# A change to a kernel

A Trainium2 kernel in raw Bass. Each change is traced through the code before it is run; then its result is given, and at the end why.

## The inputs

From the reference program:

~~~python
D_MODEL = 1024
BATCH = 1
SEQ = 256
DEPTH = 2
N_MEM = 256
EPS = 1e-6
A_WIDTH = 512
CONV_WIDTH = 3
POOL_WINDOWS = (2, 4, 8, 16)
POOL_GROUP = 128
B_WIDTH = 512
C_HEADS = 8
C_LATENT = 128
C_HEAD_DIM = 64
IDX_HEADS = 8
IDX_DIM = 64
DSA_TOPK_MAX = 256
Q_BLOCK = 128
REL_BUCKETS = 32
REL_MAX_DIST = 128
D_HEADS = 4
D_KEY = 128
D_VAL = 128
CHUNK = 64
X_HEADS = 4
X_HEAD_DIM = 256
N_KEYS = 128
N_EXPERTS = 16384
PEER_HEADS = 8
PEER_QDIM = 256
PEER_HALF = 128
PEER_TOPK = 16
PEER_BLOCK = 128
EVEN_SPLITS = (512, 512, 512, 512)
ODD_SPLITS = (1024, 128, 512, 64, 8, 512, 512, 512, 512)
EVEN_IN = 2048
ODD_IN = 3784
MIX_WIDTH = 1024
BLOCK = 128
MLA_HEADS = 8
MLA_Q_LORA = 256
MLA_KV_LORA = 128
MLA_NOPE = 64
MLA_ROPE = 32
MLA_V = 64
ROPE_BASE = 10000.0
DIL_HEADS = 8
DIL_HEAD_DIM = 64
DIL_PATTERNS = ((128, 1), (512, 4), (2048, 16))
SWA_Q_HEADS = 16
SWA_KV_HEADS = 2
SWA_HEAD_DIM = 64
SWA_WINDOW = 128
D_FF = -(-8 * D_MODEL // (3 * 256)) * 256
N_ODD = DEPTH // 2
def setup_inputs(seed=0):
    out = dict(first_inputs(seed))
    for name, value in second_inputs(seed + 1).items():
        if name != "x":
            out[name + "_2"] = value
    return out
def setup_inputs(seed=0):
    import zlib
    import numpy as np
    out = dict(_drawn_inputs(seed))
    spreads = {}
    factors = {'even_pool_scale': 2.901,
     'odd_kv_norm': 8.0,
     'odd_hg_norm': 6.684,
     'mem_norm': 5.988,
     'xattn_norm': 7.456,
     'peer_norm': 4.487,
     'e_q_norm_2': 7.498,
     'e_kv_norm_2': 4.002,
     'ffn_norm_2': 2.745,
     'o_sinks_2': 3.558}
    for name, (base, spread) in spreads.items():
        noise = np.random.default_rng([zlib.crc32(name.encode()), seed]).standard_normal(out[name].shape)
        drawn = base * np.exp(spread * noise) if base else spread * noise
        out[name] = __import__('jax').numpy.asarray(drawn.astype(out[name].dtype))
    for name, factor in factors.items():
        out[name] = (out[name] * factor).astype(out[name].dtype)
    return out
~~~

## The kernel

This version passes the check below. Parts that the changes do not touch are left out, as marked.

~~~python
from contextlib import ExitStack
import concourse.bass as bass
from concourse import mybir
import numpy as np
P = 128
T = 256
NT = T // P
D = 1024
DC = D // P
EPS = 1e-6
BLK = 1024
# ... lines 12 to 17 stand in the diff
N_KEYS = 128
KTOP = 16
# ... lines 20 to 36 left out
    VOFF[_name] = _n
    _n += _w
# ... lines 39 to 45 stand in the diff
         ("final2", DC, "final_norm_2", 0)]
NORM_NO = {n[0]: i for i, n in enumerate(NORMS)}
ADDS = {"mix0": "even_out", "x0": "x0o", "peer0": None, "mix1": "odd_out", "x1": "x1o", "peer1": None,
        "mix2": "e_out", "ffn0": "ffn0d", "mix3": "o_out", "ffn1": "ffn1d"}
def attention_items(kind):
# ... lines 51 to 56 stand in the diff
        groups.append((key, reader))
    def lin(name, n, reader, per=1):
        for m in range(n):
            g((name, m), reader)
            for b in range(per):
                blocks.append(((name, m, b), (name, m)))
    def att(kind, reader):
# ... lines 64 to 71 left out
        for tt in range(NT):
            for half in range(2):
                g((kind, "OT", tt, half), "both")
    def norm(name):
        g(("norm", name), "act")
# ... lines 77 to 82 stand in the diff
            for kp in range(4):
                blocks.append(((x + "v", hh, kp), (x + "v", hh, NT - 1)))
    def cross(l):
# ... lines 86 to 92 stand in the diff
    def peer(l):
        p = f"peer{l}"
        norm(p)
# ... lines 96 to 108 left out
            g((p + "G", q), "act")
        for n in range(N_KEYS):
# ... lines 111 to 119 stand in the diff
    lin("even_out", 8, "dve")
    cross(0)
# ... lines 122 to 194 left out
def build_stacks(nc, x, mem, vecs, cst, w_stream, iw_w, sinks, rel_bias, c_cnt, c_neg, c_masks, c_bucket,
                 c_rope, c_dil, c_swa, out):
    groups, blocks = plan_groups()
    NO = {key: n for n, (key, _) in enumerate(groups)}
    BNO = {key: n for n, (key, _) in enumerate(blocks)}
    reader = ["dve" if r == "both" else r for _, r in groups]
    both_no = {key: n for n, key in enumerate(key for key, r in groups if r == "both")}
    assert len(NO) == len(groups) and len(BNO) == len(blocks)
    seen, rank = {"act": 0, "dve": 0}, []
# ... lines 204 to 209 stand in the diff
        def sem(name):
            return ctx.enter_context(nc.semaphore(name))
        def stage(*wanted):
            with ExitStack() as scope:
                held = [scope.enter_context(nc.sbuf_tensor(name, [P] + list(shape), dt)) for name, shape, dt in wanted]
                return [t[tuple([slice(None)] * (len(w[1]) + 1))] for t, w in zip(held, wanted)]
        AR = 32768 - DC * T
# ... lines 217 to 227 stand in the diff
                ("ev_pv", [4, 272], F32), ("ev_u", [4, 256], F32), ("ev_c", [4, 256], F32), ("ev_b", [4, 256], F32),
                ("ev_cu", [4, 258], F32), ("ev_z", [4, 256], F32), ("ev_s0", [4, 272], F32), ("ev_s1", [4, 272], F32),
# ... lines 230 to 235 left out
        pr_qH, pr_qL, pr_s, pr_w, pr_v, pr_i, pr_if, pr_c, pr_cw, pr_eq, pr_m, x1_k, x1_v = stage(
            ("pr_qH", [16, 256], F32R), ("pr_qL", [16, 256], F32R), ("pr_s", [2, 16, 128], F32),
            ("pr_w", [16, 128], F32), ("pr_v", [2, 16, 16], F32), ("pr_i", [2, 16, 16], F32),
            ("pr_if", [2, 16, 16], F32), ("pr_c", [8, 256], F32), ("pr_cw", [8, 256], F32), ("pr_eq", [2048], F32),
# ... lines 240 to 254 stand in the diff
        hg_QL, hg_KL, hg_k = [hg_QL0, hg_QL1], [hg_KL0, hg_KL1], od_hf
        hg_o = hg_A.rearrange("p (a b) -> p a b", a=4)
        ml_cq, ml_ckv, ml_kr, ml_qB, ml_kB, ml_vB, ml_nf, ml_nH, ml_nL, ml_q, ml_k, ml_vA, ml_rope, ml_t, ml_neg, \
            ml_dil = stage(
                ("ml_cq", [2, 256], F32), ("ml_ckv", [256], F32), ("ml_kr", [2, 256], F32), ("ml_qB", [4, 256], F32),
                ("ml_kB", [4, 256], F32), ("ml_vB", [2, 512], F32), ("ml_nf", [3, 256], F32),
                ("ml_nH", [3, 256], F32R), ("ml_nL", [3, 256], F32R), ("ml_q", [8, 256], F32),
                ("ml_k", [8, 256], F32), ("ml_vA", [2, 512], F32), ("ml_rope", [2, 256], F32),
                ("ml_t", [2, 256], F32), ("ml_neg", [2, 256], F32), ("ml_dil", [16, 256], F32))
        sw_q, sw_k, sw_v, sw_bias = stage(("sw_q", [8, 256], F32), ("sw_k", [256], F32), ("sw_v", [2, 128], F32),
                                          ("sw_bias", [32, 256], F32))
        ff_s, ff_f, ff_aH, ff_aL = stage(("ff_s", [2, 256], F32), ("ff_f", [2, 256], F32),
                                         ("ff_aH", [FC, 256], F32R), ("ff_aL", [FC, 256], F32R))
        sb("arena", [P, 32768])
        (sq,) = stage(("sq", [DC, T], F32))
        (onehot,) = stage(("onehot", [16, P], F32))
        gact, wf, wgtH, wgtL = stage(("gact", [2, T], F32), ("wf", [2, T], F32), ("wgtH", [2, T], F32R),
# ... lines 272 to 278 left out
        vec = sb("vec", [P, NVEC])
        con = sb("con", [P, NCST])
        iww = sb("iww", [P, DC, 8])
        snk = sb("snk", [P, 16])
        rb = sb("rb", [32, 8])
# ... lines 284 to 291 stand in the diff
        x1v_dram = nc.dram_tensor("x1v_parked", [P, 2, 1024], F32, kind="Internal").ap()
        FULL = slice(None)
        hn, memn, pr_q, wgt = (hnH, hnL), (memH, memL), (pr_qH, pr_qL), (wgtH, wgtL)
        ident, ones, iota = con[:, 0:128], con[:, 128:256], con[:, 256:384]
# ... lines 296 to 302 left out
        group_done = sem("group_done")
        read_by = {"act": sem("read_by_act"), "dve": sem("read_by_dve")}
        bank_high = sem("bank_high")
        slot_in = [sem(f"slot_in{i}") for i in range(SLOTS)]
        w_high, w_low = sem("w_high"), sem("w_low")
        v_done = sem("v_done")
# ... lines 309 to 316 stand in the diff
        zero_done, ev_y, pooled = sem("zero_done"), sem("ev_y"), sem("pooled")
        att_logits, att_probs = sem("att_logits"), sem("att_probs")
        tops, exps, picks = sem("tops"), sem("exps"), sem("picks")
        onehots, weighted, wgt_high, wgt_low = [sem(n) for n in ("onehots", "weighted", "wgt_high", "wgt_low")]
        rows_out = sem("relb_rows_out")
        lb_max, lb_exp = sem("lb_max"), sem("lb_exp")
        hg_sig, hg_ln, hg_diff, hg_exp, hg_prod = [sem(n) for n in ("hg_sig", "hg_ln", "hg_diff", "hg_exp", "hg_prod")]
        ho_sq_s, silu_s, hg_y = sem("ho_squares"), sem("hg_silu"), sem("hg_y")
        ckv_sq_s, ckvn_s, rel_used = sem("ckv_sq"), sem("ckvn"), sem("rel_used")
        cq_sq_s, mla_n, mla_qk, ff_low = sem("cq_sq"), sem("mla_normed"), sem("mla_qk"), sem("ff_low")
        eps_set = sem("eps_set")
        out_done = sem("out_done")
# ... lines 329 to 350 left out
        def feed(eng, n):
            if id(eng) not in fed:
                return
            nxt, split = fed[id(eng)]
            while nxt < len(blocks) and (nxt < NBUF or last_read(nxt - NBUF) < n):
                split(eng, nxt)
                nxt += 1
            fed[id(eng)][0] = nxt
        def read_of(eng, key):
            n = NO[key]
            feed(eng, n)
            eng.wait_ge(read_by[reader[n]], rank[n])
# ... lines 363 to 369 stand in the diff
            _b += len(attention_items(kind))
            _q += 0 if kind in ("x0", "x1") else len(attention_items(kind))
# ... lines 372 to 384 left out
        ATT_V = {"x0": 256, "x1": 256, "dsa": 128, "mla": 64, "swa": 64}
        def probs_done(eng, kind, j):
            if kind in ("x0", "x1"):
                read_of(eng, (kind, "S", j))
            else:
                feed(eng, NO[(kind, "S", j)])
                eng.wait_ge(att_probs, probs_base[kind] + j + 1)
        def added(eng, name, c=DC - 1):
# ... lines 393 to 395 left out
            else:
                read_of(eng, (ADDS[name], c))
        block = ctx.enter_context(nc.Block())
        @block.sync
# ... lines 400 to 405 stand in the diff
                for slot in range(SLOTS):
                    sp.wait_ge(w_low, i * (2 * SLOTS) + (2 * slot + 2 - 2 * SLOTS))
                    sp.dma_start(ring[:, slot, :].unsqueeze(1), w_stream[bass.ds(i * SLOTS + slot, 1)].rearrange(
                        "a p n -> p a n")).then_inc(slot_in[slot], 16)
            for c in range(0, DC, 2):
                sp.wait_ge(hn_done, DC * NORM_NO["final2"] + c + 2)
                sp.dma_start(out[:, c:c + 2, :], sq[:, c:c + 2, :]).then_inc(out_done, 16)
            sp.wait_ge(out_done, 16 * DC // 2)
# ... lines 414 to 421 stand in the diff
            pool.memset(eps[:, :], EPS).then_inc(eps_set, 1)
# ... lines 423 to 449 left out
            for tt in range(NT):
                src = bass.AP(tensor=relb_dram.tensor, offset=T - 1 - tt * P, ap=[[8 * 512 - 1, P], [512, 8], [1, T]])
# ... lines 452 to 459 left out
            pool.dma_start(ml_neg, c_neg).then_inc(ml_in, 16)
            pool.dma_start(ml_rope, c_rope).then_inc(ml_in, 16)
            pool.dma_start(ml_dil, c_dil).then_inc(ml_in, 16)
            added(pool, "ffn0")
            pool.dma_start(sw_bias, c_swa).then_inc(sw_in, 16)
        @block.tensor
        def _(pe):
            at = [0]
            stands = [0]
            def bank(key):
# ... lines 470 to 478 stand in the diff
                    stands[0] = b + 1
                    pe.wait_ge(w_low, b + 1)
                return wH[:, b % NBUF, :], wL[:, b % NBUF, :]
            def product(dst, left, right, start, stop):
                (lh, ll), (rh, rl) = left, right
                pe.matmul(dst, lh, rh, start=start, stop=False, skip_group_check=True)
                pe.matmul(dst, lh, rl, start=False, stop=False, skip_group_check=True)
                return pe.matmul(dst, ll, rh, start=False, stop=stop, skip_group_check=True)
            def both(pair, *ix):
                return pair[0][ix], pair[1][ix]
            def norm(name, parts, ready, base):
                ps = bank(name)
                for c, part in enumerate(parts):
                    pe.wait_ge(ready, base + c + 1)
                    last = pe.matmul(ps[:, 0:T], ones, part, start=(c == 0), stop=(c == len(parts) - 1))
                last.then_inc(group_done, 1)
            def rms(name):
                i = NORM_NO[name]
                norm(("norm", name), [sq[:, c, :] for c in range(DC)], sq_done, DC * i)
            def normed(name, c):
                pe.wait_ge(hn_done, DC * NORM_NO[name] + c + 1)
            def lin(name, ms, src, nk=DC, per=1, width=P, rows=T, first=None):
                for m in ms:
                    ps = bank((name, m))
                    for k in range(nk):
                        blk = w((name, m, k // 8))
                        if first is not None and m == ms[0]:
                            first(k)
                        last = product(ps[0:width, 0:T], both(blk, FULL, slice(k % 8 * width, (k % 8 + 1) * width)),
                                       both(src, FULL, k), k == 0, k == nk - 1)
                    last.then_inc(group_done, 1)
# ... lines 510 to 518 left out
            def attention(kind, q_of, k_of, v_of):
                items = attention_items(kind)
                base = att_base[kind]
                hv = ATT_V[kind]
                for i in range(len(items) + ATT_LAG_O):
                    if i < len(items):
                        hd, tt = items[i]
                        span = att_span(kind, tt)
# ... lines 527 to 531 left out
                        last.then_inc(group_done, 1)
                    j = i - ATT_LAG_PT
                    if 0 <= j < len(items):
                        hd, tt = items[j]
# ... lines 536 to 542 stand in the diff
                        hd, tt = items[j]
                        ps = bank((kind, "O", j))
# ... lines 545 to 551 stand in the diff
                for tt in range(NT):
                    for half in range(2):
                        ps = bank((kind, "OT", tt, half))
                        for c in range(4):
                            cc = half * 4 + c
                            last = pe.transpose(ps[:, c * P:(c + 1) * P], att_O[:, tt, cc * P:(cc + 1) * P], ident)
                        last.then_inc(group_done, 1)
# ... lines 559 to 564 stand in the diff
                x = f"x{l}"
# ... lines 566 to 572 stand in the diff
                read_of(pe, (x + "q", 7))
# ... lines 574 to 578 left out
            def peer(l):
                p = f"peer{l}"
                rms(p)
                for b in range(2):
                    lin(p + "q", range(8 * b, 8 * b + 8), hn, first=(lambda k: normed(p, k)) if b == 0 else None)
                    read_of(pe, (p + "q", 8 * b + 7))
                    for tt in range(NT):
                        for f in range(2):
# ... lines 587 to 592 left out
                            last.then_inc(group_done, 1)
                if l == 0:
                    keys_values(1)
                for tt in range(NT):
# ... lines 597 to 600 left out
                    last.then_inc(group_done, 1)
                n0 = NO[(p + "G", 0)]
                assert at[0] == n0
                def tokens(i):
# ... lines 605 to 617 stand in the diff
                with pe.Fori(1, T // 16) as i:
                    tokens(i)
                at[0] += T // 4
                u0, b0 = NO[(p + "U", 0)], BNO[(p + "u", 0)]
# ... lines 622 to 634 stand in the diff
                    pe.wait_ge(wgt_low, i * 4 + (l * N_KEYS + j + 1))
                    pe.wait_ge(w_low, i * 8 + (b0 + 2 * j + 2))
                    blk = both((wH, wL), FULL, (b0 + 2 * j + 1) % NBUF)
# ... lines 638 to 653 left out
            def ffn(l):
                f = f"ffn{l}"
                rms(f)
                for m in range(FC):
                    for s in range(2):
                        ps = bank((f + "gu", m, s))
                        blk = w((f + "gu", m, s))
                        for k in range(DC):
                            if m == 0 and s == 0:
                                normed(f, k)
                            last = product(ps[:, 0:T], both(blk, FULL, slice(k * P, (k + 1) * P)), both(hn, FULL, k),
                                           k == 0, k == DC - 1)
# ... lines 666 to 675 stand in the diff
                product(ps[:, 0:T], both(w(("pool",)), FULL, slice(j * P, (j + 1) * P)),
                        both((poolH, poolL), FULL, j), True, True).then_inc(group_done, 1)
            read_of(pe, ("pool", 3))
            pe.wait_ge(ev_y, 4)
            lin("even_out", range(8), (ycatH, ycatL))
            cross(0)
            peer(0)
# ... lines 683 to 688 stand in the diff
                    for part in hn:
                        last = pe.matmul(ps[:, 0:8], part[:, k, tt * P:(tt + 1) * P].bitcast(F32), iww[:, k, :],
                                         start=(k == 0 and part is hn[0]), stop=(k == DC - 1 and part is hn[1]))
                last.then_inc(group_done, 1)
# ... lines 693 to 697 left out
            last.then_inc(group_done, 1)
# ... lines 699 to 756 left out
            for m in range(13):
                lin("mla_in", [m], hn, width=96 if m in n96 else P,
                    first=(lambda k: normed("mix2", k)) if m == 0 else None)
# ... lines 760 to 763 left out
            for b in range(4):
                for e in range(2):
                    for s in range(2):
                        ps = bank(("uq", 2 * b + e, s))
                        blk = w(("uq", b))
# ... lines 769 to 804 left out
        def _(act):
            links, reads, splits = [0], [0], [0]
            fed[id(act)] = [0, split_high]
            def link(ins):
                links[0] += 1
                ins.then_inc(chain_a, 1)
                act.wait_ge(chain_a, links[0])
# ... lines 812 to 815 left out
            def root(key, n):
                ps = take(key)
                act.activation(root_sb[:, :], ps[:, 0:T], ACT.Sqrt, bias=eps[:, :],
                               scale=1.0 / n).then_inc(read_by["act"], 1)
            def high(dst, src, key=None):
# ... lines 821 to 825 left out
                act.activation(dst, src, ACT.Copy).then_inc(highs, 1)
            def high_of(key, dst, scale=1.0, src=lambda ps: ps[:, 0:T]):
                ps = filled(act, key)
                act.activation(dst, src(ps), ACT.Copy, scale=scale).then_inc(bank_high, 1)
# ... lines 830 to 836 stand in the diff
                    elif name == "mix0":
                        act.wait_ge(x_in, 16)
                    elif name == "mix2":
                        act.wait_ge(hn_done, DC * NORM_NO["final"] + c + 1)
                    else:
                        adds = {"final": "peer1", "final2": "ffn1"}.get(name)
                        order = list(ADDS)
                        added(act, adds or order[order.index(name) - 1], c)
                    if i and c == 0:
                        act.wait_ge(hn_done, DC * i)
                    act.activation(sq[:, c, :], src[:, c, :], ACT.Square).then_inc(sq_done, 1)
                root(("norm", name), D)
                if name not in ("final", "final2"):
                    for c in range(DC):
                        high((memH if name == "mem" else hnH)[:, c, :], sq[:, c, :])
            def copy(key, dst, rows=P, cols=T):
                ps = take(key)
                act.activation(dst, ps[0:rows, 0:cols], ACT.Copy).then_inc(read_by["act"], 1)
            def attention(kind):
                items = attention_items(kind)
                base = att_base[kind]
                for i in range(len(items) + ATT_LAG_O):
                    if i < len(items):
                        hd, tt = items[i]
                        span = att_span(kind, tt)
                        b = base + i
                        if kind in ("x0", "x1"):
# ... lines 864 to 888 stand in the diff
                                src=lambda ps: ps[:, :].rearrange("p (a b) -> p a b", a=4))
            def cross(l):
                x = f"x{l}"
# ... lines 892 to 901 stand in the diff
            def peer(l):
                p = f"peer{l}"
                squares(p)
# ... lines 905 to 921 left out
                for tt in range(NT):
                    act.wait_ge(tops, NT * l + tt + 1)
                    act.activation(pr_e[tt], pr_e[tt], ACT.Exp).then_inc(exps, 1)
                for tt in range(NT):
                    ps = take((p + "slotT", tt))
                    act.activation(slotT[:, :, tt * P:(tt + 1) * P], ps[:, 0:3 * P].rearrange("p (a b) -> p a b", a=3),
                                   ACT.Copy).then_inc(read_by["act"], 1)
                n0 = NO[(p + "G", 0)]
# ... lines 930 to 932 left out
                with act.Fori(0, T // 16) as i:
# ... lines 934 to 940 stand in the diff
                feed(act, u0)
                assert fed[id(act)][0] == b0 + 4
                def row(i, j, v, u):
                    at = i * 4
# ... lines 945 to 951 stand in the diff
                        act.wait_ge(v_done, at + (l * N_KEYS + j - 1))
                    act.activation(wgtH[:, j % 2, :], wf[:, j % 2, :], ACT.Copy).then_inc(wgt_high, 1)
# ... lines 954 to 967 left out
            def ffn(l):
                f = f"ffn{l}"
                squares(f)
                for m in range(FC):
                    ps = take((f + "gu", m, 0))
                    if m >= 2:
                        read_of(act, (f + "gu", m - 2, 1))
                    act.activation(ff_s[:, m % 2, :], ps[:, 0:T], ACT.Silu).then_inc(read_by["act"], 1)
                    if m:
# ... lines 977 to 983 stand in the diff
            act.wait_ge(zero_done, 2)
            for m in range(16):
                dst = ev_pv[:, m, 16:272] if m < 4 else (ev_u, ev_c, ev_b)[(m - 4) % 3][:, (m - 4) // 3, :]
                copy(("even_in", m), dst)
# ... lines 988 to 993 stand in the diff
                high_of(("pool", j), ycatH[:, 4 + j, :], scale=V("even_pool_scale", j))
# ... lines 995 to 1003 left out
            act.wait_ge(read_by["act"], reads[0])
# ... lines 1005 to 1072 left out
        def _(dve):
            links, reads, splits = [0], [0], [0]
            fed[id(dve)] = [0, split_low]
            def link(ins):
                links[0] += 1
                ins.then_inc(chain_v, 1)
                dve.wait_ge(chain_v, links[0])
# ... lines 1080 to 1094 left out
            def rms(name):
                _, _, gain, col = NORMS[NORM_NO[name]]
                src = mem_raw if name == "mem" else h
                dst = h if name == "final" else sq
                H, L = (memH, memL) if name == "mem" else hn
                whole = name in ("final", "final2")
                root(("norm", name))
                for c in range(DC + 1):
                    if c < DC:
                        dve.scalar_tensor_tensor(dst[:, c, :], src[:, c, :], V(gain, col + c), root_sb[:, :],
                                                 ALU.mult, ALU.mult).then_inc(hn_done if whole else values, 1)
                    if c and not whole:
                        low(L[:, c - 1, :], sq[:, c - 1, :], H[:, c - 1, :]).then_inc(hn_done, 1)
            def add(name):
                for m in range(DC):
                    ps = take((ADDS[name], m))
                    dve.tensor_tensor(h[:, m, :], h[:, m, :], ps[:, 0:T], ALU.add).then_inc(read_by["dve"], 1)
            def attention(kind):
                items = attention_items(kind)
                base = att_base[kind]
                hv = ATT_V[kind]
                for i in range(len(items) + ATT_LAG_O):
                    if i < len(items):
# ... lines 1118 to 1135 stand in the diff
                            ext = span
                            if kind == "swa":
                                ext = span + 1
                                link(dve.tensor_copy(L[:, span:ext], snk[:, hd:hd + 1]))
                            dve.wait_ge(read_by["dve"], reads[0])
                            if kind == "dsa":
                                link(dve.tensor_tensor(L[:, 0:span], L[:, 0:span], od_sel[:, tt, 0:span], ALU.add))
                            dve.tensor_reduce(nmax, L[:, 0:ext], AX.X, ALU.max, negate=True).then_inc(att_logits, 1)
                    j = i - ATT_LAG_O
# ... lines 1145 to 1152 stand in the diff
                for tt in range(NT):
                    for half in range(2):
                        place = (FULL, slice(half * 4, half * 4 + 4), slice(tt * P, (tt + 1) * P))
                        low_of((kind, "OT", tt, half), att_OTL[place], att_OTH[place],
                               src=lambda ps: ps[:, :].rearrange("p (a b) -> p a b", a=4))
            def peer(l):
# ... lines 1159 to 1229 left out
                n0 = NO[(p + "G", 0)]
# ... lines 1231 to 1244 left out
                u0, b0 = NO[(p + "U", 0)], BNO[(p + "u", 0)]
# ... lines 1246 to 1264 left out
                        row(i, j, True, True)
# ... lines 1266 to 1272 stand in the diff
                    dve.tensor_tensor(h[:, c, :], h_back[:, c, :], psacc[c // 2][:, (c % 2) * T:(c % 2 + 1) * T],
# ... lines 1274 to 1279 left out
            def ffn(l):
                f = f"ffn{l}"
                rms(f)
                for m in range(FC):
# ... lines 1284 to 1287 left out
                    dve.tensor_tensor(ff_f[:, m % 2, :], ff_s[:, m % 2, :], ps[:, 0:T],
                                      ALU.mult).then_inc(read_by["dve"], 1)
                    if m:
# ... lines 1291 to 1298 stand in the diff
            dve.tensor_tensor(lbv[:, 0:4], gam[:, 0:4], lbv[:, 16:20], ALU.subtract)
# ... lines 1300 to 1305 left out
            dve.wait_ge(cnt_in, 16)
# ... lines 1307 to 1318 left out
                                  ALU.subtract).then_inc(values, 1)
# ... lines 1320 to 1325 stand in the diff
                link(dve.tensor_scalar(ev_z[:, j, :], ev_cu[:, j, 0:256], V("even_conv_w", j), None, ALU.mult))
# ... lines 1327 to 1457 left out
            for c in range(3):
                low(ml_nL[:, c, :], ml_nf[:, c, :], ml_nH[:, c, :]).then_inc(mla_n, 1)
            r = slice(0, 96)
            for hd in range(8):
                for s in range(2):
                    ps = take(("uq", hd, s))
                    dve.tensor_tensor(ml_t[r, s, :], ps[r, 0:T], ml_rope[r, s, :], ALU.mult).then_inc(read_by["dve"], 1)
                dve.wait_ge(read_by["dve"], reads[0])
                dve.tensor_tensor(ml_q[r, hd, :], ml_t[r, 0, :], ml_t[r, 1, :], ALU.add).then_inc(mla_qk, 1)
                dve.wait_ge(mla_qk, hd + 1)
            attention("mla")
            add("mix2")
# ... lines 1470 to 1475 stand in the diff
            rms("final2")
            assert reads[0] == seen["dve"]
def _tables():
    f = np.float32
    tok = np.arange(T)
    cst = np.zeros((P, NCST), f)
# ... lines 1482 to 1494 left out
    onehot = (np.arange(32)[:, None] == bucket[None, :]).astype(f)
    inv = 10000.0 ** (-np.arange(0, 32, 2, dtype=f) / f(32))
# ... lines 1497 to 1511 left out
    return dict(cst=cst, c_cnt=cnt, c_neg=neg, c_masks=masks, c_bucket=onehot, c_rope=rope, c_dil=dil, c_swa=swa)
def _weight_stream(a):
# ... lines 1514 to 1531 left out
    groups, blocks = plan_groups()
    out = np.zeros((len(blocks), P, BLK), np.float32)
    for n, (key, _) in enumerate(blocks):
# ... lines 1535 to 1636 left out
~~~

## The check

Each version is built for the chip and then run in the instruction-level simulator with its race detector on. The run must end, and the outputs must be finite and agree with the reference within bounds. A version can fail by a data race, a semaphore race, a deadlock, NaN or inf, wrong values, a read of memory that it has not written, or a refusal by the build. The simulator fills memory that was never written with NaN and refuses most reads of bytes that still belong to an earlier tile. The race detector takes semaphore waits and drains, with what follows from them, as order. Queue order serves between TensorE's matmuls and transposes, except in the row-tile case below; on another engine it does not order a compute instruction's write after an earlier compute instruction's read, whatever the distance. It also counts as data races, when nothing orders them, two engines on one PSUM bank and 32-partition quadrant, reads included; two matmuls from different row tiles of one tiling mode into one bank and quadrant; and two Pool instructions in which different Q7 cores both read or both write the same 16 partitions, the cores being counted from each operand's start partition. A wait on an engine's compute instruction covers its earlier compute instructions. Most reads of SBUF or PSUM bytes last written under another tensor's name are refused, padding included.

## Change 1, to the kernel above

~~~diff
--- before.py
+++ after.py
@@ -12,6 +12,7 @@
 SLOTS = 2
 NBUF = 4
 BANKS = 4
+ALL_BANKS = 8
 FAR = -3.0e38
 GONE = -3.3e38
 NEG = -1.0e30
@@ -39,7 +40,7 @@
 NVEC = _n
 CST = {"ident": 0, "ones": 128, "iota": 256}
 NCST = 384
-NORMS = [("mem", DC, "mem_norm", 0), ("mix0", DC, "mix_norm", 0), ("x0", DC, "xattn_norm", 0),
+NORMS = [("mix0", DC, "mix_norm", 0), ("mem", DC, "mem_norm", 0), ("x0", DC, "xattn_norm", 0),
          ("peer0", DC, "peer_norm", 0), ("mix1", DC, "mix_norm", 8), ("x1", DC, "xattn_norm", 8),
          ("peer1", DC, "peer_norm", 8), ("final", DC, "final_norm", 0), ("mix2", DC, "attn_norm_2", 0),
          ("ffn0", DC, "ffn_norm_2", 0), ("mix3", DC, "attn_norm_2", 8), ("ffn1", DC, "ffn_norm_2", 8),
@@ -51,6 +52,7 @@
     heads = {"x0": 4, "x1": 4, "dsa": 8, "mla": 16, "swa": 16}[kind]
     return [(h, tt) for h in range(heads) for tt in range(NT)]
 ATT_LAG_PT, ATT_LAG_O = 2, 3
+DEEP = 4
 def plan_groups():
     groups, blocks = [], []
     def g(key, reader):
@@ -77,6 +79,8 @@
     def keys_values(l):
         x = f"x{l}"
         lin(x + "k", 8, "act")
+        if l == 0:
+            norm(x)
         for hh in range(2):
             for tt in range(NT):
                 g((x + "v", hh, tt), "act")
@@ -86,7 +90,8 @@
         x = f"x{l}"
         if l == 0:
             keys_values(0)
-        norm(x)
+        else:
+            norm(x)
         lin(x + "q", 8, "act")
         att(x, "act")
         lin(x + "o", 8, "dve")
@@ -111,9 +116,12 @@
             g((p + "U", n), "act")
             blocks.append(((p + "u", n), (p + "U", n)))
             blocks.append(((p + "v", n), ("peer", l, n)))
-    norm("mem")
     norm("mix0")
-    lin("even_in", 16, "act")
+    for m in range(16):
+        g(("even_in", m), "act")
+        blocks.append((("even_in", m, 0), ("even_in", m)))
+        if m == 7:
+            norm("mem")
     blocks.append((("pool",), ("pool", 3)))
     for j in range(4):
         g(("pool", j), "both")
@@ -204,6 +212,14 @@
     for r in reader:
         seen[r] += 1
         rank.append(seen[r])
+    bank_of, before, holder, turn = [], [], {}, 0
+    for n, (key, _) in enumerate(groups):
+        looped = key[0] in ("peer0G", "peer0U", "peer1G", "peer1U")
+        turn = key[1] % BANKS if looped else 0 if groups[n - 1][0][0] in ("peer0U", "peer1U") else turn
+        bank_of.append(turn)
+        before.append(holder.get(turn))
+        holder[turn] = n
+        turn = (turn + 1) % ALL_BANKS
     with ExitStack() as ctx:
         def sb(name, shape, dt=F32):
             return ctx.enter_context(nc.sbuf_tensor(name, shape, dt))
@@ -217,11 +233,11 @@
         h = stage(("h_before", [AR], F32), ("h", [DC, T], F32))[1]
         (gates,) = stage(("gates", [N_KEYS, T], F32))
         (h_back,) = stage(("h_back", [DC, T], F32))
-        MEM0, ATT0 = AR - 2 * DC * T, AR - 2 * DC * T - 8704
+        MEM0, ATT0 = AR - 2 * DC * T, AR - 2 * DC * T - 9344
         _, memH, memL = stage(("mem_before", [MEM0], F32), ("memH", [DC, T], F32R), ("memL", [DC, T], F32R))
         _, att_L, att_P, att_PT, att_O, att_OTH, att_OTL = stage(
-            ("att_before", [ATT0], F32), ("att_L", [3, 260], F32), ("att_P", [3, 260], F32),
-            ("att_PT", [3, 256], F32), ("att_O", [2, 1024], F32), ("att_OTH", [8, 256], F32R),
+            ("att_before", [ATT0], F32), ("att_L", [DEEP, 258], F32), ("att_P", [DEEP, 258], F32),
+            ("att_PT", [DEEP, 256], F32), ("att_O", [2, 1024], F32), ("att_OTH", [8, 256], F32R),
             ("att_OTL", [8, 256], F32R))
         ev_pv, ev_u, ev_c, ev_b, ev_cu, ev_z, ev_s0, ev_s1, ev_s2, ev_s3, ev_pool, ev_cnt, ycat, poolH, poolL, \
             ycatH, ycatL, mem_raw = stage(
@@ -240,15 +256,15 @@
             ("pr_m", [14, 8, 16], F32), ("x1_k", [2, 256], F32), ("x1_v", [2, 512], F32))
         pr_tv, pr_px, pr_pa, pr_pb, pr_paf, pr_pbf = [pr_m[:, k] for k in range(6)]
         pr_e, pr_g, pr_i1, pr_i2 = [[pr_m[:, 6 + 2 * k], pr_m[:, 7 + 2 * k]] for k in range(4)]
-        od_q, od_ckv, od_ik, od_iq, od_hq, od_hf, od_hg, od_hi, od_ckvn, od_ckvT, od_iw, od_sel, od_neg, od_relb, \
-            od_yH, od_yL, od_rel, od_sc, od_rows, hg_A, hg_f, hg_QL0, hg_QL1, hg_KL0, hg_KL1, hg_dq, hg_dk, \
+        od_q, od_ckv, od_ik, od_iq, od_hq, od_hf, od_hg, od_hi, od_ckvn, od_ckvT, od_iw, od_sel, od_relb, \
+            od_yH, od_yL, od_neg, od_rel, od_sc, od_rows, hg_A, hg_f, hg_QL0, hg_QL1, hg_KL0, hg_KL1, hg_dq, hg_dk, \
             hg_mask, hg_S, hg_X = stage(
                 ("od_q", [8, 256], F32), ("od_ckv", [256], F32), ("od_ik", [256], F32), ("od_iq", [4, 256], F32),
                 ("od_hq", [4, 256], F32), ("od_hf", [4, 256], F32), ("od_hg", [4, 256], F32),
                 ("od_hi", [2, 512], F32), ("od_ckvn", [256], F32), ("od_ckvT", [2, 128], F32),
-                ("od_iw", [2, 8], F32), ("od_sel", [2, 256], F32), ("od_neg", [2, 256], F32),
+                ("od_iw", [2, 8], F32), ("od_sel", [2, 256], F32),
                 ("od_relb", [16, 256], F32), ("od_yH", [8, 256], F32R), ("od_yL", [8, 256], F32R),
-                ("od_rel", [2, 256], F32), ("od_sc", [2, 256], F32), ("od_rows", [512], F32),
+                ("od_neg", [2, 256], F32), ("od_rel", [2, 256], F32), ("od_sc", [2, 256], F32), ("od_rows", [512], F32),
                 ("hg_A", [1024], F32), ("hg_f", [1024], F32), ("hg_QL0", [1024], F32), ("hg_QL1", [1024], F32),
                 ("hg_KL0", [1024], F32), ("hg_KL1", [1024], F32), ("hg_dq", [512], F32), ("hg_dk", [512], F32),
                 ("hg_mask", [8, 128], F32), ("hg_S", [8, 128], F32), ("hg_X", [4, 128], F32))
@@ -284,8 +300,8 @@
         slotT = sb("slotT", [P, 3, T])
         small = sb("small", [P, 96])
         lbv = sb("lbv", [P, 24])
-        psum = [ctx.enter_context(nc.psum_tensor(f"bank{i}", [P, 512], F32)) for i in range(BANKS)]
-        psacc = [ctx.enter_context(nc.psum_tensor(f"acc{i}", [P, 512], F32)) for i in range(4)]
+        psum = [ctx.enter_context(nc.psum_tensor(f"bank{i}", [P, 512], F32)) for i in range(ALL_BANKS)]
+        psacc = psum[BANKS:]
         relb_dram = nc.dram_tensor("relb_rows", [P, 8, 512], F32, kind="Internal").ap()
         h_dram = nc.dram_tensor("h_parked", [2, P, DC, T], F32, kind="Internal").ap()
         x1k_dram = nc.dram_tensor("x1k_parked", [P, 8, T], F32, kind="Internal").ap()
@@ -309,8 +325,8 @@
         values, highs = sem("values"), sem("highs")
         sq_done, hn_done, h_ready = sem("sq_done"), sem("hn_done"), sem("h_ready")
         chain_v, chain_a = sem("chain_v"), sem("chain_a")
-        x_in, mem_in, cst_in, cnt_in, odd_in_s, rb_in, ml_in, sw_in = [
-            sem(n) for n in ("x_in", "mem_in", "cst_in", "cnt_in", "odd_consts_in", "relb_in", "mla_consts_in",
+        x_in, mem_in, con_in, cst_in, cnt_in, odd_in_s, rb_in, ml_in, sw_in = [
+            sem(n) for n in ("x_in", "mem_in", "tables_in", "small_weights_in", "cnt_in", "odd_consts_in", "relb_in", "mla_consts_in",
                              "swa_bias_in")]
         h_parked, h_back_in, kv_back_in = [sem(n) for n in ("h_parked", "h_back_in", "x1_kv_back_in")]
         kv_parked = [sem(f"x1_kv_parked{i}") for i in range(2)]
@@ -363,7 +379,7 @@
         def filled(eng, key):
             feed(eng, NO[key])
             eng.wait_ge(group_done, NO[key] + 1)
-            return psum[NO[key] % BANKS]
+            return psum[bank_of[NO[key]]]
         att_base, probs_base, _b, _q = {}, {}, 0, 0
         for kind in ("x0", "dsa", "x1", "mla", "swa"):
             att_base[kind], probs_base[kind] = _b, _q
@@ -400,6 +416,9 @@
         def _(sp):
             npairs = len(blocks) // 2
             assert npairs % SLOTS == 0
+            sp.dma_start(h, x).then_inc(x_in, 16)
+            sp.dma_start(con[:, :], cst).then_inc(con_in, 16)
+            sp.dma_start(vec[:, :], vecs).then_inc(con_in, 16)
             for p in range(SLOTS):
                 sp.dma_start(ring[:, p, :], w_stream[p]).then_inc(slot_in[p], 16)
             with sp.Fori(1, npairs // SLOTS) as i:
@@ -414,8 +433,7 @@
         @block.gpsimd
         def _(pool):
             pool.dma_start(mem_raw, mem).then_inc(mem_in, 16)
-            pool.dma_start(h, x).then_inc(x_in, 16)
-            for dst, src in ((con[:, :], cst), (vec[:, :], vecs), (iww[:, :, :], iw_w), (snk[:, :], sinks),
+            for dst, src in ((iww[:, :, :], iw_w), (snk[:, :], sinks),
                              (rb[:, :], rel_bias)):
                 pool.dma_start(dst, src).then_inc(cst_in, 16)
             pool.dma_start(ev_cnt, c_cnt).then_inc(cnt_in, 16)
@@ -470,9 +488,11 @@
                 n = NO[key]
                 assert n == at[0], (key, n, at[0])
                 at[0] += 1
-                if n >= BANKS:
-                    pe.wait_ge(read_by[reader[n - BANKS]], rank[n - BANKS])
-                return psum[n % BANKS]
+                reused(n)
+                return psum[bank_of[n]]
+            def reused(n):
+                if before[n] is not None:
+                    pe.wait_ge(read_by[reader[before[n]]], rank[before[n]])
             def w(key):
                 b = BNO[key]
                 if b >= stands[0]:
@@ -536,7 +556,7 @@
                         ps = bank((kind, "PT", j))
                         probs_done(pe, kind, j)
                         for s in range(att_span(kind, tt) // P):
-                            last = pe.transpose(ps[:, s * P:(s + 1) * P], att_P[:, j % 3, s * P:(s + 1) * P], ident)
+                            last = pe.transpose(ps[:, s * P:(s + 1) * P], att_P[:, j % DEEP, s * P:(s + 1) * P], ident)
                         last.then_inc(group_done, 1)
                     j = i - ATT_LAG_O
                     if 0 <= j < len(items):
@@ -545,7 +565,7 @@
                         read_of(pe, (kind, "PT", j))
                         ns = att_span(kind, tt) // P
                         for s in range(ns):
-                            last = pe.matmul(ps[:, 0:hv], att_PT[:, j % 3, s * P:(s + 1) * P], v_of(hd, s),
+                            last = pe.matmul(ps[:, 0:hv], att_PT[:, j % DEEP, s * P:(s + 1) * P], v_of(hd, s),
                                              start=(s == 0), stop=(s == ns - 1))
                         last.then_inc(group_done, 1)
                 read_of(pe, (kind, "O", len(items) - 1))
@@ -559,6 +579,8 @@
             def keys_values(l):
                 x = f"x{l}"
                 lin(x + "k", range(8), memn)
+                if l == 0:
+                    rms(x)
                 for hh in range(2):
                     token_major([(x + "v", hh, tt) for tt in range(NT)], [(x + "v", hh, kp) for kp in range(4)], memn)
             def cross(l):
@@ -566,7 +588,8 @@
                 if l == 0:
                     normed("mem", DC - 1)
                     keys_values(0)
-                rms(x)
+                else:
+                    rms(x)
                 lin(x + "q", range(8), hn, first=lambda k: normed(x, k))
                 if l:
                     pe.wait_ge(kv_back_in, 32)
@@ -605,13 +628,13 @@
                     for b in range(BANKS):
                         n = n0 + b
                         if isinstance(i, int):
-                            pe.wait_ge(read_by[reader[n - BANKS]], rank[n - BANKS])
+                            reused(n)
                         else:
                             pe.wait_ge(read_by["act"], i * BANKS + (rank[n0] + b - BANKS))
                         pe.wait_ge(onehots, i * BANKS + (l * T // 4 + b + 1))
                         for j in range(4):
                             k = (4 * b + j) % 8
-                            last = pe.matmul(psum[n % BANKS][:, j * P:(j + 1) * P], onehot[:, k, :],
+                            last = pe.matmul(psum[bank_of[n]][:, j * P:(j + 1) * P], onehot[:, k, :],
                                              onehot[:, 8 + k, :], start=True, stop=True)
                         last.then_inc(group_done, 1)
                 tokens(0)
@@ -622,13 +645,13 @@
                 def first(i, j):
                     n = u0 + j
                     if isinstance(i, int):
-                        pe.wait_ge(read_by[reader[n - BANKS]], rank[n - BANKS])
+                        reused(n)
                     else:
                         pe.wait_ge(read_by["act"], i * 4 + (rank[u0] + j - BANKS))
                     pe.wait_ge(w_low, i * 8 + (b0 + 2 * j + 1))
                     blk = both((wH, wL), FULL, (b0 + 2 * j) % NBUF)
                     for k in range(DC):
-                        last = product(psum[n % BANKS][:, 0:T], both(blk, FULL, slice(k * P, (k + 1) * P)),
+                        last = product(psum[bank_of[n]][:, 0:T], both(blk, FULL, slice(k * P, (k + 1) * P)),
                                        both(hn, FULL, k), k == 0, k == DC - 1)
                     last.then_inc(group_done, 1)
                 def second(i, j):
@@ -666,10 +689,11 @@
                         last.then_inc(group_done, 1)
                 pe.wait_ge(ff_low, FC * (l + 1))
                 lin(f + "d", range(8), (ff_aH, ff_aL), nk=FC)
-            pe.wait_ge(cst_in, 80)
+            pe.wait_ge(con_in, 32)
+            rms("mix0")
+            lin("even_in", range(8), hn, first=lambda k: normed("mix0", k))
             rms("mem")
-            rms("mix0")
-            lin("even_in", range(16), hn, first=lambda k: normed("mix0", k))
+            lin("even_in", range(8, 16), hn)
             for j in range(4):
                 ps = bank(("pool", j))
                 pe.wait_ge(pooled, j + 1)
@@ -683,6 +707,7 @@
             rms("mix1")
             lin("odd_in", range(26), hn, first=lambda k: normed("mix1", k))
             token_major([("hi", tt) for tt in range(NT)], [("hi", kp) for kp in range(4)], hn)
+            pe.wait_ge(cst_in, 48)
             for tt in range(NT):
                 ps = bank(("iw", tt))
                 for k in range(DC):
@@ -830,7 +855,6 @@
             def squares(name):
                 i = NORM_NO[name]
                 src = mem_raw if name == "mem" else h
-                feed(act, NO[("norm", name)])
                 for c in range(DC):
                     if name == "mem":
                         act.wait_ge(mem_in, 16)
@@ -864,25 +888,25 @@
                             ps = take((kind, "S", i))
                         feed(act, NO[(kind, "S", i)])
                         act.wait_ge(att_logits, b + 1)
-                        if i >= 3:
-                            act.wait_ge(group_done, NO[(kind, "PT", i - 3)] + 1)
-                            read_of(act, (kind, "O", i - 3))
-                        nmax, total = small[:, i % 3:i % 3 + 1], small[:, 4 + i % 3:5 + i % 3]
+                        if i >= DEEP:
+                            act.wait_ge(group_done, NO[(kind, "PT", i - DEEP)] + 1)
+                            read_of(act, (kind, "O", i - DEEP))
+                        nmax, total = small[:, i % DEEP:i % DEEP + 1], small[:, 4 + i % DEEP:5 + i % DEEP]
                         if kind in ("x0", "x1"):
-                            act.activation(att_P[:, i % 3, 0:span], ps[:, 0:span], ACT.Exp, bias=nmax,
+                            act.activation(att_P[:, i % DEEP, 0:span], ps[:, 0:span], ACT.Exp, bias=nmax,
                                            scale=att_scale(kind, hd), accum_out=total).then_inc(read_by["act"], 1)
                         else:
                             ext = span + (1 if kind == "swa" else 0)
-                            act.activation(att_P[:, i % 3, 0:ext], att_L[:, i % 3, 0:ext], ACT.Exp, bias=nmax,
+                            act.activation(att_P[:, i % DEEP, 0:ext], att_L[:, i % DEEP, 0:ext], ACT.Exp, bias=nmax,
                                            accum_out=total).then_inc(att_probs, 1)
                     j = i - ATT_LAG_PT
                     if 0 <= j < len(items):
                         hd, tt = items[j]
                         span = att_span(kind, tt)
                         ps = take((kind, "PT", j))
-                        if j >= 3:
-                            act.wait_ge(group_done, NO[(kind, "O", j - 3)] + 1)
-                        act.activation(att_PT[:, j % 3, 0:span], ps[:, 0:span], ACT.Copy).then_inc(read_by["act"], 1)
+                        if j >= DEEP:
+                            act.wait_ge(group_done, NO[(kind, "O", j - DEEP)] + 1)
+                        act.activation(att_PT[:, j % DEEP, 0:span], ps[:, 0:span], ACT.Copy).then_inc(read_by["act"], 1)
                 for tt in range(NT):
                     for half in range(2):
                         high_of((kind, "OT", tt, half), att_OTH[:, half * 4:half * 4 + 4, tt * P:(tt + 1) * P],
@@ -892,10 +916,12 @@
                 if l == 0:
                     for m in range(8):
                         copy((x + "k", m), x_k[:, m, :])
+                    squares(x)
                     for hh in range(2):
                         for tt in range(NT):
                             copy((x + "v", hh, tt), x_v[:, tt, hh * 512:(hh + 1) * 512], cols=512)
-                squares(x)
+                else:
+                    squares(x)
                 for m in range(8):
                     copy((x + "q", m), x_q[:, m, :])
                 attention(x)
@@ -934,7 +960,7 @@
                     for b in range(BANKS):
                         act.wait_ge(group_done, i * BANKS + (n0 + b + 1))
                         act.activation(gates[:, :, bass.ds(i * 16 + 4 * b, 4)],
-                                       psum[(n0 + b) % BANKS][:, :].rearrange("p (t n) -> p n t", t=4),
+                                       psum[bank_of[n0 + b]][:, :].rearrange("p (t n) -> p n t", t=4),
                                        ACT.Copy).then_inc(read_by["act"], 1)
                 reads[0] += T // 4
                 u0, b0 = NO[(p + "U", 0)], BNO[(p + "u", 0)]
@@ -945,7 +971,7 @@
                     act.wait_ge(group_done, at + (u0 + j + 1))
                     if not isinstance(i, int) or at + j >= 2:
                         act.wait_ge(weighted, at + (l * N_KEYS + j - 1))
-                    act.activation(gact[:, j % 2, :], psum[(u0 + j) % BANKS][:, 0:T],
+                    act.activation(gact[:, j % 2, :], psum[bank_of[u0 + j]][:, 0:T],
                                    ACT.Gelu_apprx_tanh).then_inc(read_by["act"], 1)
                     act.wait_ge(weighted, at + (l * N_KEYS + j + 1))
                     if not isinstance(i, int) or at + j >= 2:
@@ -977,7 +1003,6 @@
                         high(ff_aH[:, m - 1, :], ff_f[:, (m - 1) % 2, :], (f + "gu", m - 1, 1))
                 high(ff_aH[:, FC - 1, :], ff_f[:, (FC - 1) % 2, :], (f + "gu", FC - 1, 1))
             act.wait_ge(eps_set, 1)
-            squares("mem")
             squares("mix0")
             act.wait_ge(lb_max, 1)
             act.activation(lbv[:, 8:16], lbv[:, 0:8], ACT.Exp).then_inc(lb_exp, 1)
@@ -988,6 +1013,7 @@
                 if m == 7:
                     for k in range(4):
                         high(poolH[:, k, :], ev_pool[:, k, :])
+                    squares("mem")
             for j in range(4):
                 high(ycatH[:, j, :], ycat[:, j, :])
             for j in range(4):
@@ -1118,18 +1144,18 @@
                         hd, tt = items[i]
                         span = att_span(kind, tt)
                         b = base + i
-                        nmax = small[:, i % 3:i % 3 + 1]
-                        mx = small[:, 8 + i % 3:9 + i % 3]
+                        nmax = small[:, i % DEEP:i % DEEP + 1]
+                        mx = small[:, 8 + i % DEEP:9 + i % DEEP]
                         scale = att_scale(kind, hd)
-                        if i >= 3:
-                            probs_done(dve, kind, i - 3)
+                        if i >= DEEP:
+                            probs_done(dve, kind, i - DEEP)
                         if kind in ("x0", "x1"):
                             ps = filled(dve, (kind, "S", i))
                             link(dve.tensor_reduce(mx, ps[:, 0:span], AX.X, ALU.max))
                             dve.tensor_scalar(nmax, mx, -scale, None, ALU.mult).then_inc(att_logits, 1)
                         else:
                             ps = take((kind, "S", i))
-                            L = att_L[:, i % 3, :]
+                            L = att_L[:, i % DEEP, :]
                             dve.scalar_tensor_tensor(L[:, 0:span], ps[:, 0:span], scale,
                                                      att_bias(kind, hd, tt)[:, 0:span], ALU.mult,
                                                      ALU.add).then_inc(read_by["dve"], 1)
@@ -1145,8 +1171,8 @@
                     if 0 <= j < len(items):
                         hd, tt = items[j]
                         probs_done(dve, kind, j)
-                        inv = small[:, 12 + j % 3:13 + j % 3]
-                        link(dve.reciprocal(inv, small[:, 4 + j % 3:5 + j % 3]))
+                        inv = small[:, 12 + j % DEEP:13 + j % DEEP]
+                        link(dve.reciprocal(inv, small[:, 4 + j % DEEP:5 + j % DEEP]))
                         ps = take((kind, "O", j))
                         dve.tensor_scalar(att_O[:, tt, hd * hv:(hd + 1) * hv], ps[:, 0:hv], inv, None,
                                           ALU.mult).then_inc(read_by["dve"], 1)
@@ -1266,7 +1292,6 @@
                 for j in range(4):
                     row(N_KEYS // 4 - 1, j, j < 3, j < 2)
                 fed[id(dve)][0] = b0 + 2 * N_KEYS
-                feed(dve, u0 + N_KEYS)
                 dve.wait_ge(v_done, (l + 1) * N_KEYS)
                 dve.wait_ge(h_back_in, 16 * (l + 1))
                 for c in range(DC):
@@ -1291,8 +1316,7 @@
                         low(ff_aL[:, m - 1, :], ff_f[:, (m - 1) % 2, :], ff_aH[:, m - 1, :]).then_inc(ff_low, 1)
                 low(ff_aL[:, FC - 1, :], ff_f[:, (FC - 1) % 2, :], ff_aH[:, FC - 1, :]).then_inc(ff_low, 1)
                 add(f)
-            dve.wait_ge(cst_in, 80)
-            rms("mem")
+            dve.wait_ge(con_in, 32)
             rms("mix0")
             gam = vec[:, VOFF["hgrn_gamma"]:VOFF["hgrn_gamma"] + 8]
             link(dve.tensor_tensor(lbv[:, 16:20], gam[:, 0:4], gam[:, 4:8], ALU.max))
@@ -1320,6 +1344,7 @@
             feed(dve, NO[("even_in", 7)])
             for k in range(4):
                 low(poolL[:, k, :], ev_pool[:, k, :], poolH[:, k, :]).then_inc(pooled, 1)
+            rms("mem")
             for j in range(4):
                 read_of(dve, ("even_in", 4 + 3 * j + 2))
                 link(dve.tensor_tensor(ev_cu[:, j, 2:258], ev_c[:, j, :], ev_u[:, j, :], ALU.mult))
@@ -1470,6 +1495,7 @@
             ffn(0)
             rms("mix3")
             dve.wait_ge(sw_in, 16)
+            dve.wait_ge(cst_in, 48)
             attention("swa")
             add("mix3")
             ffn(1)
~~~

### Trace

**Step 1, the hunks in order.**
- `ALL_BANKS = 8`, `DEEP = 4`: new constants.
- `NORMS`: mix0 becomes 0, mem 1. The plan puts norm mem after even_in 7 and norm x0 between x0k and x0v.
- `bank_of`, `before`: the PSUM bank of each group and that bank's earlier user.
- `ATT0 = AR - 2 * DC * T - 9344`; att_L and att_P become [4,258], att_PT [4,256].
- `od_neg` moves behind `od_yL`.
- Eight banks, `psacc = psum[BANKS:]`; `con_in` splits off `cst_in`; x, cst and vecs move to the sync queue.
- PE: `reused`, `% DEEP`, moved rms calls, `cst_in` 48.
- ACT: one feed removed, `% DEEP`, squares moved.
- DVE: `% DEEP`, rms mem moved, one feed removed, waits changed.

**Step 2, norm counters.** Does each engine meet the norms in the same order? ACT: `squares("mix0")`, `squares("mem")` after even_in 7, then x0. PE and DVE keep that order. mem has i=1: ACT waits hn_done 8, PE waits sq_done 9..16, and DVE's lows bring hn_done to 16, which x0 (i=2) waits for. The highs run mix0 8, pool 4, mem 8, ycat 4; DVE produces mix0, pool, mem, ycat. The counts agree. `normed("mem", 7)` asks for 16, which is right.

**Step 3, weight feeds.** Can the moved norm starve PE? Groups: norm mix0 0, even_in 0..7 are 1..8, norm mem 9, even_in 8 is 10. `feed(dve, NO[("even_in", 7)])` feeds while last_read(nxt-4) < 8, so blocks 0..10 are split before DVE blocks on poolH. PE needs only blocks 0..7 to reach group 9. ACT feeds to the same point in the copy of even_in 7. For x0, DVE at norm x0 (n) has last_read of k4..k7 below n, so the four v blocks of hh=0 are fed as well, and `filled` on S feeds the rest. ACT reaches `squares(x)` after k7, and DVE has finished add mix0 by its own order. The removed feed in `squares` is replaced by the one inside `take` in `root`; PE needs no block for the norm itself. No cycle appears.

**Step 4, PSUM banks.** G and U sit at key[1] % 4, banks 0..3, as the loop code expects: iteration i, b=2 uses bank 2, and the wait i*4+(rank[n0]+2-4) is the reader four groups back. U0 waits for G60. psacc is banks 4..7. Its earlier readers lie before G, and `wgt_low` stands behind them on DVE. After U127, turn=0: norm mix1 takes bank 0, and odd_in 3 takes bank 4. `before` there names a group ahead of the peer loop, not DVE's psacc read. Yet `normed("mix1", k)` in lin's first group waits for hn_done, which comes after squares that waited for `added` of peer0. That closes it. After peer1, norm final is bank 0 and norm mix2 bank 1; mla_in starts only behind mix2's hn_done, so the same holds.

**Step 5, small columns and lags.** nmax 0..3, total 4..7, mx 8..11, inv 12..15: disjoint inside attention. At i=4 ACT waits for PT 0 filled and O 0 read, covering att_P slot 0 and total 4. At i=31 slot 3 waits for item 27. DVE waits for probs of i-4 before rewriting nmax or att_L. att_PT at j=4 waits for O 0. For swa, ext is 257, within 258.

**Step 6, constants.** `con_in` 32 is two DMAs and is waited for by PE and DVE. `cst_in` 48 is three, waited for by PE before iww and by DVE before snk. rb is used after that on PE as far as printed.

**Step 7, arena addresses in words.** AR = 32768 - 2048 = 30720. MEM0 = 30720 - 4096 = 26624. ATT0 = 26624 - 9344 = 17280; it was 17920. The att tensors take 1032+1032+1024+2048+2048+2048 = 9232, which fits below MEM0. What lives alongside attention and reaches past 17280?

- od: q 2048, ckv 2304, ik 2560, iq 3584, hq 4608, hf 5632, hg 6656, hi 7680, ckvn 7936, ckvT 8192, iw 8208, sel 8720, relb 12816, yH 14864, yL 16912. od_neg is 16912..17424 and overlaps att_L slot 0. Printed dsa code reads od_sel there, not od_neg; the lines using od_neg are left out. Keeping relb, yH and yL below 17280 appears sound.
- sw: 2048+256+256+8192 = 10752, clear.
- ml: cq 512, ckv 768, kr 1280, qB 2304, kB 3328, vB 4352, nf 5120, nH 5888, nL 6656, q 8704, k 10752, vA 11776, rope 12288, t 12800, neg 13312, dil 13312+4096 = 17408.

So ml_dil ends at 17408, 128 words past ATT0. Under the old ATT0 there were 512 words free.

**Step 8, following that overlap.** ml_dil row 15 is 17152..17408, so its columns 128..255 are 17280..17408, the same bytes as att_L slot 0 columns 0..127. `pool.dma_start(ml_dil, c_dil)` fills it ahead of attention mla. Item 0 of mla is hd 0, tt 0: DVE executes `scalar_tensor_tensor(L[:, 0:span], ...)` with L = att_L[:, 0, :], overwriting those words. Items 4, 8, ..., 28 do it again. The kind has 16 heads, 32 items; the bias comes from `att_bias(kind, hd, tt)[:, 0:span]`, whose body is left out. ml_dil has 16 rows, matching eight dilated heads times two token tiles, so the last row serves the last item, 31 (hd 15, tt 1). Its span should be 256, since the later token tile sees all earlier keys. That read takes ml_dil columns 128..255, last written under the name att_L. The check refuses such a read.

**Step 9, is it a race first?** The writer at item 28 and the reader at item 31 are both DVE, and `dve.wait_ge(read_by["dve"], reads[0])` covers the write in between. ml_in is waited for on the unseen path before ml_rope is used, and the three DMAs share that semaphore. Order is thus likely present, and the ownership check is what trips. Were it not refused, logits would stand in for bias in the last head: wrong values.

**Step 10, weighing.** The norm reordering, feeds, eight banks and DEEP indices hold. The clear fault is ml_dil overlapping att_L by 128 words once ATT0 drops to 17280. It does not depend on the schedule. A race on the same bytes or plain wrong values rank below. The forecast is a refused read in attention mla.

Verdict before the run: it reads memory that it has not written, or goes out of bounds (chance of passing: 6 in 100).

### Result

The version read memory that it had not written, or went out of bounds.

~~~text
RuntimeError: Attempt to read data for sbuf tensor ml_dil (id: 99) accessed memory that's potentially conflicting with
  - att_L (line 230, 
~~~

## Trying a fix

Step 8 found this: the message's ml_dil (id: 99) is the bias read, and att_L (line 230, where the message is cut) the later tensor on words 17280..17408. A repair can keep `ml_dil` below 17280; placing the likely spent `ml_t` last does that and keeps `DEEP`.

~~~diff
--- before.py
+++ after.py
@@ -271,11 +271,11 @@
         hg_QL, hg_KL, hg_k = [hg_QL0, hg_QL1], [hg_KL0, hg_KL1], od_hf
         hg_o = hg_A.rearrange("p (a b) -> p a b", a=4)
-        ml_cq, ml_ckv, ml_kr, ml_qB, ml_kB, ml_vB, ml_nf, ml_nH, ml_nL, ml_q, ml_k, ml_vA, ml_rope, ml_t, ml_neg, \
-            ml_dil = stage(
+        ml_cq, ml_ckv, ml_kr, ml_qB, ml_kB, ml_vB, ml_nf, ml_nH, ml_nL, ml_q, ml_k, ml_vA, ml_rope, ml_neg, ml_dil, \
+            ml_t = stage(
                 ("ml_cq", [2, 256], F32), ("ml_ckv", [256], F32), ("ml_kr", [2, 256], F32), ("ml_qB", [4, 256], F32),
                 ("ml_kB", [4, 256], F32), ("ml_vB", [2, 512], F32), ("ml_nf", [3, 256], F32),
                 ("ml_nH", [3, 256], F32R), ("ml_nL", [3, 256], F32R), ("ml_q", [8, 256], F32),
                 ("ml_k", [8, 256], F32), ("ml_vA", [2, 512], F32), ("ml_rope", [2, 256], F32),
-                ("ml_t", [2, 256], F32), ("ml_neg", [2, 256], F32), ("ml_dil", [16, 256], F32))
+                ("ml_neg", [2, 256], F32), ("ml_dil", [16, 256], F32), ("ml_t", [2, 256], F32))
         sw_q, sw_k, sw_v, sw_bias = stage(("sw_q", [8, 256], F32), ("sw_k", [256], F32), ("sw_v", [2, 128], F32),
                                           ("sw_bias", [32, 256], F32))
~~~

ml_neg becomes 12288..12800, ml_dil 12800..16896 and ml_t 16896..17408, the same total. Only ml_t meets att_L, and the DVE waits on mla_qk after its last printed reads, before attention writes there. The risks are a left-out use of `ml_t` during attention, and a data race elsewhere that the refused read hid. These are less likely than a pass. Chance of passing: 80 in 100.

The patched version passed the check.

The pass confirms that `ml_dil` had to leave the words of `att_L`, and it settles for the simulator the feared left-out use of `ml_t` during attention; the version was not run on a chip. The patch cures the fault: the 128 shared words now belong to `ml_t`, and `DEEP`, the banks and the waits stay. `od_neg` still overlaps `att_L` by 144 words, so its left-out uses have to end before `attention("dsa")`.

## Why change 1 failed

The deciding rule is the check's own: most reads of bytes last written under another tensor's name are refused. In the passing kernel `ATT0` at 17920 left 512 words above the `ml_` stage, and that gap protected the bias table.

A chip would be harmed by the code alone: masked logits would stand in row 15 of the bias, and no printed line reloads it. Not run.

The trace in hindsight. The forecast was right, and by the real cause. Step 7 decided it, with the two end addresses, and step 8 followed them to row 15. Recounted, their sums hold.

Step 6 says that `rb` is used on PE "as far as printed", but apart from its allocation and its load by DMA no line that uses it is printed.

Step 8 guessed that row 15 serves item 31 with a span of 256, as `att_bias` and `att_span` are left out; the message confirms the tensor pair, not the item. Step 9 assumed an unseen wait on `ml_in`. Step 7 left the od stage's overlap open, since `od_neg` is used in omitted lines; the patched version keeps that layout, and its pass settles that doubt for the simulator. The same pass covers the feeds, banks and norm order of steps 2 to 4.

To carry over. When a change deepens a buffer and moves the base of an overlaid region down, add up in words the end of every stage that is live beside it. Where a tensor crosses the new base, the values it holds on the shared words must have had their last read before the first write there.
